# A change to a kernel

A Trainium2 kernel in raw Bass. Each change is traced through the code before it is run; then its result is given, and at the end why.

## The inputs

From the reference program:

~~~python
D_MODEL = 2048
BATCH = 1
SEQ = 256
DEPTH = 1
GRID_W = 64
CTX_LEN = 256
RWKV_HEADS = 16
RWKV_HEAD_DIM = 64
RWKV_WIDTH = RWKV_HEADS * RWKV_HEAD_DIM
DECAY_LORA = 96
ICL_LORA = 96
GATE_LORA = 64
RWKV_GN_EPS = 64e-5
GLA_HEADS = 4
GLA_KEY_DIM = 128
GLA_VAL_DIM = 256
GLA_QK_WIDTH = GLA_HEADS * GLA_KEY_DIM
GLA_V_WIDTH = GLA_HEADS * GLA_VAL_DIM
GLA_GATE_LORA = 16
GLA_TAU = 16.0
GLA_CHUNK = 64
GLA_NORM_EPS = 1e-5
D_FF_RAW = -(-8 * D_MODEL // 3)
D_FF = -(-D_FF_RAW // 256) * 256
NORM_EPS = 1e-6
RWKV_SPLITS = (RWKV_WIDTH, RWKV_WIDTH, RWKV_WIDTH, DECAY_LORA, DECAY_LORA, ICL_LORA, ICL_LORA, GATE_LORA)
GLA_SPLITS = (GLA_QK_WIDTH, GLA_QK_WIDTH, GLA_V_WIDTH, GLA_V_WIDTH, GLA_GATE_LORA, GLA_GATE_LORA)
RWKV_IN = sum(RWKV_SPLITS)
MIX_IN = RWKV_IN + sum(GLA_SPLITS)
N_IN = MIX_IN + 2 * D_MODEL
kernel_name = 'hybrid_rwkv7_gla_gated_dit_block'
~~~

The reference program's inputs, by name, type and shape:

~~~text
x: float32 [1, 256, 2048]
c: float32 [1, 2048]
ctx: float32 [1, 256, 2048]
c_ctx: float32 [2048]
ada_w: float32 [1, 2048, 12288]
ada_b: float32 [1, 12288]
norm_pre_mix: float32 [1, 2048]
norm_post_mix: float32 [1, 2048]
norm_pre_ffn: float32 [1, 2048]
norm_post_ffn: float32 [1, 2048]
w_in: float32 [1, 2048, 10720]
shift_mu: float32 [1, 3520]
rwkv_w0: float32 [1, 2, 1024]
rwkv_w2: float32 [1, 2, 96, 1024]
rwkv_a0: float32 [1, 2, 1024]
rwkv_a2: float32 [1, 2, 96, 1024]
rwkv_g2: float32 [1, 64, 1024]
rwkv_k_k: float32 [1, 1024]
rwkv_k_a: float32 [1, 1024]
rwkv_r_k: float32 [1, 16, 64]
rwkv_ln_g: float32 [1, 1024]
rwkv_ln_b: float32 [1, 1024]
w_rwkv_up: float32 [1, 1024, 2048]
gla_alpha_up: float32 [1, 2, 16, 512]
gla_alpha_b: float32 [1, 2, 512]
gla_norm_g: float32 [1, 1024]
w_gla_up: float32 [1, 1024, 2048]
w_out: float32 [1, 2048, 2048]
ffn_w_gate: float32 [1, 2048, 5632]
ffn_w_up: float32 [1, 2048, 5632]
ffn_w_down: float32 [1, 5632, 2048]
~~~

## The kernel

This version passes the check below. Parts that the changes do not touch are left out, as marked.

~~~python
import math
from contextlib import ExitStack
import concourse.bass as bass
from concourse import mybir
D = 2048
SEQ = 256
CTX = 256
GRID_W = 64
GRID_H = SEQ // GRID_W
RH, RD = 16, 64
RW = RH * RD
LORA = 96
# ... lines 13 to 17 left out
P = 128
KT = D // P
# ... lines 20 to 40 left out
COL, _n = {}, 0
for _name, _rows in PARAM_ROWS:
    COL[_name] = _n
    _n += _rows
PROWS = -(-_n // P)
# ... lines 46 to 54 left out
RAW = 4
TILE = 2048
KH = 8
# ... lines 58 to 64 left out
def hybrid_block(nc, A, out):
# ... lines 66 to 69 left out
    def sem(name):
        live.append(nc.alloc_semaphore(name=name))
        return live[-1]
# ... lines 73 to 94 left out
    def alloc(stack, name, shape, dt=f32):
        return stack.enter_context(nc.sbuf_tensor(name, shape, dt))
# ... lines 97 to 99 left out
    with top:
        ident = alloc(top, "ident", [P, P])
        ones = alloc(top, "ones", [P, P])
        head_ones = alloc(top, "head_ones", [P, P])
        prm = alloc(top, "prm", [P, PROWS * P])
        modv = alloc(top, "modv", [P, 6 * KT, 2])
        siluc = alloc(top, "siluc", [P, 2, KT])
# ... lines 107 to 109 left out
        def col(name, n=0, w=1):
            return prm[:, COL[name] + n:COL[name] + n + w]
        class Raw:
            def __init__(self, tag, slots):
                self.slots = slots
                self.landed = [nc.alloc_semaphore(name=f"{tag}_w_landed{n}") for n in range(RAW)]
            def prefetch(self, eng, n, src, shape):
                eng.dma_start(self.slots[:, n].rearrange("p (k n) -> p k n", k=shape[0]), src)\
                   .then_inc(self.landed[n], 16)
            def prefetch_all(self, eng, sources, shape):
                for n, src in enumerate(sources):
                    self.prefetch(eng, n, src, shape)
            def close(self):
                live.extend(self.landed)
        class Ring:
            def __init__(self, stack, tag, raw, before=0, prefetched=True, split=RAW, parts=(None, None)):
                self.R, self.S = RAW, split
                self.owner, self.raw, self.landed = raw, raw.slots, raw.landed
                self.landed_before, self.prefetched = 16 * before // RAW, prefetched
# ... lines 129 to 135 left out
            def load(self, eng, src, m, t, shape):
# ... lines 137 to 143 left out
                eng.dma_start(self.raw[:, s, 0:w].rearrange("p (k n) -> p k n", k=shape[0]), src)\
                   .then_inc(self.landed[s], 16)
            def load_beside(self, eng, sources, m, t):
# ... lines 147 to 149 left out
                for src, n in sources:
                    eng.dma_start(self.raw[:, s, 0:KT * wide].rearrange("p (k n) -> p k n", k=KT)[:, :, at:at + n], src)\
                       .then_inc(self.landed[s], 16)
                    at += n
            def prefetch(self, eng, tiles, sources, shape):
                for n, src in enumerate(sources):
                    t = tiles - self.R + n
                    eng.wait_ge(self.lo_odd if t % 2 else self.lo_even, t // 2 + 1)
                    self.owner.prefetch(eng, n, src, shape)
# ... lines 159 to 179 left out
                return self.i * self.per + (self.const + n)
        def halves(t, n):
            return t // 2 + n if isinstance(t, int) else t.i * (t.per // 2) + (t.const // 2 + n)
        def landings(t, before):
            if isinstance(t, int):
                return before + 16 * (t // RAW + 1)
            return t.i * (16 * t.per // RAW) + (before + 16 * (t.const // RAW + 1))
        def tile_no(i, per, const):
            return i * per + const if isinstance(i, int) else Tile(i, per, const)
        def bodies(eng, n, body, peel):
            first = 1 if peel else 0
            if peel:
                body(0)
            if n - first == 1:
                body(first)
            elif n > first:
                with eng.Fori(first, n) as i:
                    body(i)
        def mm3(pe, o, wh, wl, xh, xl, first, last):
            pe.matmul(o, wh, xh, start=first, stop=False)
            pe.matmul(o, wh, xl, start=False, stop=False)
            return pe.matmul(o, wl, xh, start=False, stop=last)
        def mm_wide(pe, o, wh, wl, x, k, first, last):
            both, hi = o.rearrange("p (a t) -> p a t", a=2), o[:, 0:SEQ]
            if first:
                pe.matmul(both, wh, x[:, :, k, :], start=True, stop=False)
                return pe.matmul(hi, wl, x[:, 0, k, :], start=False, stop=last)
            pe.matmul(hi, wl, x[:, 0, k, :], start=False, stop=False)
            return pe.matmul(both, wh, x[:, :, k, :], start=False, stop=last)
        ph_hx, ph_h = ExitStack(), ExitStack()
        tail_at = -(-nc.sbuf_base // 32) * 32
        with ph_hx:
            hx = alloc(ph_hx, "h_of_x", [P, KT, SEQ])
            late_sum = alloc(ph_hx, "late_sum", [P, LATE_N * P // 32])
            with ph_h:
                h_pair = alloc(ph_h, "h", [P, 2, KT, TOK], f32r)
                h_hi, h_lo = h_pair[:, 0], h_pair[:, 1]
                ahead_at = nc.sbuf_base
                raw = Raw("h", alloc(ph_h, "h_w_raw", [P, RAW, TILE]))
                late_at = nc.sbuf_base + 4 * (2 * RAW * TILE + 2 * SEQ)
                late_acc = nc.alloc_sbuf_tensor_at("late_acc", [P, LATE_N * P], f32, offset=late_at)
                early = EarlyLora(ph_h, locals(), A)
                gates = Gates(locals(), A)
                phase_inputs(nc, A, locals())
                end_phase()
                phase_w_in(nc, A, locals())
                raw.close()
                end_phase()
            gates.place(ph_hx)
            phase_gla(nc, A, out, locals())
            end_phase()
            phase_rwkv_pre(nc, A, out, locals())
            end_phase()
            phase_tail(nc, A, out, locals())
            end_phase()
def phase_inputs(nc, A, env):
    alloc, psum, sem, col = (env[k] for k in ("alloc", "psum", "sem", "col"))
    ident, ones, head_ones, prm, modv = (env[k] for k in ("ident", "ones", "head_ones", "prm", "modv"))
    h_hi, h_lo = env["h_hi"], env["h_lo"]
    one_minus_mu, half_mu, one_minus_ka = env["one_minus_mu"], env["half_mu"], env["one_minus_ka"]
    raw, siluc = env["raw"], env["siluc"]
    vectors = {n: A[n].rearrange("a (r p) -> (a r) p", p=P) for n in
               ("norm_pre_mix", "norm_post_mix", "norm_pre_ffn", "norm_post_ffn", "ada_b", "c",
                "rwkv_k_k", "rwkv_k_a", "rwkv_ln_g", "rwkv_ln_b", "gla_norm_g")}
    vectors["c_ctx"] = A["c_ctx"].rearrange("(r p) -> r p", p=P)
    vectors["mu"] = A["shift_mu"][:, 0:3 * RW].rearrange("a (r p) -> (a r) p", p=P)
    for n in ("rwkv_w0", "rwkv_a0", "gla_alpha_b"):
        vectors[n] = A[n].rearrange("a d (r p) -> (a d r) p", p=P)
    vectors["rwkv_r_k"] = A["rwkv_r_k"].rearrange("a (r h) k -> (a r) (h k)", h=2)
    pieces = []
    for name, rows in PARAM_ROWS:
        if name == "mu_lora":
            for n in range(5):
                w = LORA if n < 4 else GLORA
                q = COL[name] + n
                pieces.append((q // P, q % P, 1, w, A["shift_mu"][:, LORA_COLS[n]:LORA_COLS[n] + w]))
            continue
        q, at = COL[name], 0
        while at < rows:
            take = min(rows - at, P - (q + at) % P)
# ... lines 260 to 265 stand in the diff
    s_xt = [sem(f"i_tokens_landed{n}") for n in range(4)]
    s_xT = sem("i_tokens_transposed")
    s_fm = sem("i_tokens_evacuated")
    s_sq = sem("i_squares_summed")
    s_ms = sem("i_mean_squares_ready")
    s_std = sem("i_std_ready")
    s_rstd = sem("i_rstd_ready")
    s_diag = sem("i_diagonals_ready")
    s_ew = [sem(f"i_early_w_landed{n}") for n in range(2)]
    s_ehi, s_elo, s_eused = sem("i_early_w_hi"), sem("i_early_w_lo"), sem("i_early_w_used")
    early = env["early"]
    s_sig = sem("i_c_sigmoid")
    s_sc = sem("i_c_silu")
    s_used = sem("i_ada_tile_used")
    s_rowc = sem("i_ada_row_copied")
    s_modp = sem("i_ada_columns_made")
    s_modc = sem("i_ada_columns_ready")
    s_gain = sem("i_gain_ready")
    s_h = sem("i_h_ready")
    s_hh = sem("i_h_hi_ready")
    s_hl, s_hlo = sem("i_h_lo_even_ready"), sem("i_h_lo_odd_ready")
    ada = A["ada_w"].rearrange("a (k p) n -> p (a k) n", p=P)
    CW = 512
    PANELS = LATE * P // CW
    TILES = 4 * PANELS
    EARLY_LOADS = (9, 15, 22, 28)
    FIRST_EARLY = 14
    def panel(p):
        return p // 2 + PANELS // 2 * (p % 2)
    with ExitStack() as st:
        prow = alloc(st, "prow", [P, PROWS, P])
        xt = alloc(st, "xt", [P, 2, D])
# ... lines 298 to 303 stand in the diff
        diag = alloc(st, "i_diag", [P, 4, P])
        hbuf = alloc(st, "hbuf", [P, 2, TOK])
        rows = alloc(st, "ada_rows", [P, 2, CW])
        gain = alloc(st, "gain", [P, KT, 2])
        p_row = [psum(st, f"p_row{n}", CW) for n in range(2)]
        p_col = psum(st, "p_col", 512)
        p_xT = early.banks[2:4]
        e_n = early.WIDE * KT // early.GROUPS
        e_raw = [xt[:, n, 0:e_n] for n in range(2)]
        junk = fm[:].rearrange("p k t -> p (k t)")
        def low(eng, k, done_sem):
            eng.wait_ge(s_h, k + 1)
            eng.wait_ge(s_hh, k + 1)
            eng.tensor_tensor(h_lo[:, k, :], hbuf[:, k % 2, :], b32(h_hi[:, k, :]), ALU.subtract)\
               .then_inc(done_sem, 1)
        tokens = [(xt[:, 0], A["ctx"][0, 0:P, :]), (xt[:, 1], A["ctx"][0, P:2 * P, :]),
                  (x_rows[:, 0], A["x"][0, 0:P, :]), (x_rows[:, 1], A["x"][0, P:2 * P, :])]
        with nc.Block() as block:
            @block.gpsimd
            def _(pool):
                made = [0]
                def make(ins):
                    made[0] += 1
                    ins.then_inc(s_const, 1)
                    pool.wait_ge(s_const, made[0])
                make(pool.memset(prow[:], 0.0))
                make(pool.memset(ident[:], 0.0))
                make(pool.affine_select(out=ident[:], in_=ident[:], compare_op=ALU.not_equal, fill=1.0, base=0,
                                        pattern=[[-1, P]], channel_multiplier=1))
                make(pool.memset(c_cols[:], 0.0))
                make(pool.memset(ones[:], 1.0))
                make(pool.memset(sel[:], 0.0))
                for g in range(4):
                    make(pool.affine_select(out=sel[:], in_=sel[:], compare_op=ALU.not_equal, fill=1.0, base=-32 * g,
                                            pattern=[[-1, 2]], channel_multiplier=1))
                make(pool.memset(head_ones[:], 0.0))
                for b in (0, 64):
                    make(pool.memset(head_ones[b:b + 64, b:b + 64], 1.0))
                for k in range(1, KT, 2):
                    low(pool, k, s_hlo)
            @block.sync
            def _(sp):
                for n, (to, src) in enumerate(tokens):
                    sp.dma_start(to, src).then_inc(s_xt[n], 16)
                for t in range(TILES):
                    if t >= RAW:
                        sp.wait_ge(s_used, t - RAW + 1)
# ... lines 351 to 356 stand in the diff
                            sp.wait_ge(s_xT, 16)
                        if j >= 2:
                            sp.wait_ge(s_elo, j - 1)
                        early.load(sp, e_raw[j % 2], j, s_ew[j % 2])
                sources, shape = first_w_in(A)
                for n, src in enumerate(sources):
                    sp.wait_ge(s_used, TILES - RAW + 1 + n)
                    sp.dma_start(raw.slots[:, n].rearrange("p (k n) -> p k n", k=shape[0]), src)\
                      .then_inc(raw.landed[n], 16)
            @block.tensor
            def _(pe):
                pe.wait_ge(s_const, 3)
                def turn(b):
                    g, n = b // 4, b % 4
                    if b >= 2:
                        pe.wait_ge(s_fm, b - 1)
                    for f in range(4):
                        last = pe.matmul(p_xT[b % 2][:, f * P:(f + 1) * P],
                                         tokens[n][0][:, (4 * g + f) * P:(4 * g + f + 1) * P], diag[:, n, :],
                                         start=True, stop=True)
                    last.then_inc(s_xT, 1)
                def early_half(n):
                    j, half, o = n // 8, n // 4 % 2, n % 4
                    if n % 8 == 0:
                        pe.wait_ge(s_elo, j + 1)
                        pe.wait_ge(s_fm, 16)
                    if o == 0:
                        pe.wait_ge(s_hh, 4 * j + 2 * half + 2)
                        pe.wait_ge(s_hl, 2 * j + half + 1)
                        pe.wait_ge(s_hlo, 2 * j + half + 1)
                    last = early.multiply(pe, j, o, range(2 * half, 2 * half + 2))
                    if n % 8 == 7:
                        last.then_inc(s_eused, 1)
                def columns(p):
                    pe.wait_ge(s_rowc, p + 1)
                    pe.wait_ge(s_modc, p)
                    for f in range(4):
# ... lines 394 to 408 stand in the diff
                    pe.wait_ge(raw.landed[t % RAW], 16 * (t // RAW + 1))
                    for g in range(4):
# ... lines 411 to 419 stand in the diff
                        early_half(t - FIRST_EARLY)
                early_half(TILES - FIRST_EARLY)
                columns(PANELS - 1)
                for n in range(TILES - FIRST_EARLY + 1, 8 * (early.GROUPS - 1)):
                    early_half(n)
# ... lines 425 to 440 stand in the diff
                        act.wait_ge(s_eused, j - 1)
                    act.activation(early.hi[:, j % 2], e_raw[j % 2], ACT.Copy).then_inc(s_ehi, 1)
                for k in range(KT):
                    if k == KT - 4:
                        early_hi(early.GROUPS - 1)
                    if k % 4 == 0:
                        act.wait_ge(s_fm, k + 4)
                        act.wait_ge(s_gain, k // 4 + 1)
                    for v, lo in ((1, 0), (0, CTX)):
                        last = act.activation(h_hi[:, k, lo:lo + CTX], fm[:, k, lo:lo + CTX], ACT.Identity,
                                              bias=modv[:, k, v:v + 1], scale=gain[:, k, v:v + 1])
                    last.then_inc(s_hh, 1)
                    if k % 4 == 3 and k < KT - 1:
                        early_hi(k // 4)
            @block.vector
            def _(dve):
                def evac(b):
                    g, n = b // 4, b % 4
# ... lines 459 to 466 stand in the diff
                dve.reciprocal(stat[:, 1, :], stat[:, 1, :]).then_inc(s_rstd, 1)
                dve.wait_ge(s_rstd, 1)
# ... lines 469 to 483 stand in the diff
                dve.tensor_scalar(one_minus_ka[:], col("rwkv_k_a", 0, PAIRS), -1.0, 1.0, ALU.mult, ALU.add)
                def row(p):
                    dve.wait_ge(s_used, 4 * p + 4)
                    if p >= 2:
                        dve.wait_ge(s_modp, p - 1)
                    dve.tensor_copy(rows[:, p % 2, :], p_row[p % 2][:]).then_inc(s_rowc, 1)
                def mod(p):
                    at = 4 * panel(p)
                    dve.wait_ge(s_modp, p + 1)
                    dve.tensor_tensor(modv[:, at:at + 4, :], p_col[:, 0:8].rearrange("p (f v) -> p f v", v=2),
                                      col("ada_b", at, 4).unsqueeze(2).broadcast_to([P, 4, 2]), ALU.add)\
                       .then_inc(s_modc, 1)
                def group(j):
                    dve.wait_ge(s_modc, 2 * j + 2)
                    at = slice(4 * j, 4 * j + 4)
                    dve.scalar_tensor_tensor(out=gain[:, at, :], in0=modv[:, KT + 4 * j:KT + 4 * j + 4, :], scalar=1.0,
                                             in1=col("norm_pre_mix", 4 * j, 4).unsqueeze(2).broadcast_to([P, 4, 2]),
                                             op0=ALU.add, op1=ALU.mult).then_inc(s_gain, 1)
                    dve.wait_ge(s_gain, j + 1)
                    dve.wait_ge(s_fm, 16)
                    for k in range(4 * j, 4 * j + 4):
                        if k >= 2:
                            dve.wait_ge(s_hlo if k % 2 else s_hl, k // 2)
                        for v, lo in ((1, 0), (0, CTX)):
                            last = dve.tensor_scalar(hbuf[:, k % 2, lo:lo + CTX], fm[:, k, lo:lo + CTX],
                                                     gain[:, k, v:v + 1], modv[:, k, v:v + 1], ALU.mult, ALU.add)
                        last.then_inc(s_h, 1)
                        if k % 2 == 0:
                            low(dve, k, s_hl)
                def early_lo(j):
                    dve.wait_ge(s_ehi, j + 1)
# ... lines 515 to 527 stand in the diff
                    if j < 3:
                        row(2 * j + 2)
                        early_lo(j)
                    if j == 2:
                        early_lo(3)
W_IN_SEGMENTS = [(0, 4, True, T_R), (RW, 8, False, T_K), (RWKV_IN, 2, True, T_GQ),
                 (RWKV_IN + GQW, 6, False, T_GK), (RWKV_IN + 2 * GQW + GVW, 4, True, T_GG)]
GLA_GATES = 18
def first_w_in(A):
    w, c0 = A["w_in"].rearrange("a (k p) n -> p (a k) n", p=P), W_IN_SEGMENTS[0][0]
    return [w[:, KH * (m % 2):KH * (m % 2) + KH, c0 + 256 * (m // 2):c0 + 256 * (m // 2 + 1)]
            for m in range(RAW)], (KH, 256)
def phase_w_in(nc, A, env):
    alloc, psum, sem, Ring = (env[k] for k in ("alloc", "psum", "sem", "Ring"))
    h_hi, h_lo, px = env["h_hi"], env["h_lo"], env["px"]
    tile_no, bodies, mm3, mm_wide = (env[k] for k in ("tile_no", "bodies", "mm3", "mm_wide"))
    h_x = env["h_pair"][:, :, :, CTX:]
    s_low, s_hx = sem("w_in_low_half_copied"), sem("w_in_h_of_x_rejoined")
    s_early, s_ecopy = sem("w_in_lora_made"), sem("w_in_lora_copied")
    hx, early = env["hx"], env["early"]
    s_evac = sem("w_in_group_copied")
    s_out = [sem(f"w_in_group_stored{g}") for g in range(2)]
    w = A["w_in"].rearrange("a (k p) n -> p (a k) n", p=P)
    n_bodies = sum(s[1] for s in W_IN_SEGMENTS) // 2
    with ExitStack() as st:
        ring = Ring(st, "p", env["raw"], LATE * P // 512 * 4)
        low = alloc(st, "p_low", [P, 2, SEQ])
        assert nc.sbuf_base == env["late_at"]
        stage = nc.alloc_sbuf_tensor_at("stage", [P, 2, 2, TOK], f32, offset=env["late_at"] + 4 * LATE_N * P)
        late = LateModulation(st, env, A)
        pp = [psum(st, f"p_in{g}", 2 * TOK) for g in range(2)]
        def segments(eng, body):
            before, prev = 0, None
            for seg in W_IN_SEGMENTS:
                n = seg[1] // 2
                bodies(eng, n, lambda i: body(seg, i, before, prev), True)
                prev = (seg, n - 1, before)
                before += n
            return prev
        def start(i, before):
            return isinstance(i, int) and i + before == 0
        def toks(seg):
            return slice(CTX, TOK) if seg[2] else slice(0, TOK)
        def wide_before(b):
            at = n = 0
            for seg in W_IN_SEGMENTS:
                if at >= b:
                    break
                n += seg[1] // 2 if seg[2] else 0
                at += seg[1] // 2
            return n
        with nc.Block() as block:
            @block.sync
            def _(sp):
                def body(seg, i, before, prev):
                    for m in range(4):
                        src = w[:, KH * (m % 2):KH * (m % 2) + KH, bass.ds(i * 512 + (seg[0] + 256 * (m // 2)), 256)]
                        ring.load(sp, src, m, tile_no(i, 4, m + 4 * before), (KH, 256))
                        if m < 3 and not (isinstance(i, int) and i == 0):
                            late.load(sp, seg, i, 2 * m + 2, 2 * m + 4, 1)
                        elif m < 3 and prev:
                            late.load(sp, prev[0], prev[1], 2 * m + 2, 2 * m + 4)
                        elif m == 3:
                            late.load(sp, seg, i, 0, 2)
                segments(sp, body)
                env["gates"].load_ahead(sp, ring, 4 * n_bodies)
            @block.scalar
            def _(act):
                def store_lora(n):
                    act.wait_ge(s_ecopy, n + 1)
                    act.dma_start(lora_rows(px, P * n, LORA_WIDE[n]), stage[0:LORA_WIDE[n], n % 2, n // 2, :])\
                       .then_inc(s_out[n % 2], 16)
                def store(seg, i, before, g, back=0):
                    act.wait_ge(s_evac, i * 2 + (2 * (before - back) + g + 1))
                    act.dma_start(px[bass.ds(i * 4 + (seg[3] + 2 * g - 4 * back), 2), :, toks(seg)]
                                  .rearrange("f p t -> p f t"), stage[:, g, :, toks(seg)]).then_inc(s_out[g], 16)
                def body(seg, i, before, prev):
                    for m in range(4):
                        ring.split_hi(act, m, tile_no(i, 4, m + 4 * before))
                        if m == 1 and not (isinstance(i, int) and i == 0):
# ... lines 608 to 724 left out
class LateModulation:
    def __init__(self, st, env, A):
        assert sorted(LATE_ORDER) == [(k, cg) for k in range(KT) for cg in range(LATE_N * P // LATE_CW)]
        alloc, sem = env["alloc"], env["sem"]
        self.w = A["ada_w"].rearrange("a (k p) n -> p (a k) n", p=P)
        self.c, self.acc = env["siluc"], env["late_acc"]
# ... lines 731 to 771 left out
        nc, self.alloc = env["nc"], env["alloc"]
# ... lines 773 to 833 left out
def phase_rwkv_pre(nc, A, out, env):
    alloc, psum, sem, col, px = (env[k] for k in ("alloc", "psum", "sem", "col", "px"))
# ... lines 836 to 860 left out
    with ExitStack() as st:
# ... lines 862 to 895 left out
        with nc.Block() as block:
# ... lines 897 to 981 left out
            def _(act):
# ... lines 983 to 989 left out
                act.activation(lx[0:GLORA, 4, :], lx[0:GLORA, 4, :], ACT.Sigmoid).then_inc(s_lact, 1)
# ... lines 991 to 1008 left out
                for j in range(PAIRS):
# ... lines 1010 to 1020 left out
                    for d in range(2):
                        for w, name in enumerate(("rwkv_w0", "rwkv_a0")):
                            act.wait_ge(s_z, 4 * j + 2 * d + w + 1)
                            act.activation(sg[:, b, w, d, :], pz[2 * w + d][:], ACT.Sigmoid,
# ... lines 1025 to 1121 left out
def phase_rwkv_scan(nc, A, out, env, y_sum, yb, raw):
    alloc, psum, sem = (env[k] for k in ("alloc", "psum", "sem"))
# ... lines 1124 to 1131 left out
    with ExitStack() as st:
# ... lines 1133 to 1136 left out
        eye = env["ident"]
# ... lines 1138 to 1158 left out
        S = pair_of("S", [U8, C])
# ... lines 1160 to 1226 left out
        with nc.Block() as block:
# ... lines 1228 to 1256 left out
            def _(dve):
# ... lines 1258 to 1299 left out
                def turn(c, d, l, src):
                    dve.transpose(turned[d][:], src).then_inc(sm("turned", d), 1)
                    dve.wait_ge(sm("turned", d), c * GROW + (l + 1))
                    dve.tensor_tensor(quads(step[d][:]), quads(turned[d][:]), mask(LEVEL + l, d), ALU.mult)\
                       .then_inc(sm("step", d), 1)
                def stage(c, d, l):
                    dve.wait_ge(sm("step", d), c * GROW + l)
                    dve.wait_ge(sm("level", d), c * GROW + l)
                    turn(c, d, l, narrow(level(d, l - 1)))
# ... lines 1309 to 1333 left out
                def open_(c, d):
# ... lines 1335 to 1337 left out
                    turn(c, d, 0, first[d][:])
# ... lines 1339 to 1471 left out
            def _(pe):
# ... lines 1473 to 1535 left out
                def grow(c, d, l):
# ... lines 1537 to 1543 left out
                    src, of = (grown, held(l - 1)) if l else (first, tok)
                    for j, h in UNITS:
                        last = pe.matmul(placed(l)(level(d, l), j, h), of(step[d], j, h), of(src[d], j, h),
# ... lines 1547 to 1648 left out
def phase_gla(nc, A, out, env):
    alloc, psum, sem, col, px = (env[k] for k in ("alloc", "psum", "sem", "col", "px"))
    ident, ones, yb_d = (env[k] for k in ("ident", "ones", "yb_d"))
    BT = SEQ // P
    LEVELS = 8
    VT = GVW // P
    (s_w, s_lx, s_q, s_k, s_v, s_g, s_zero, s_z, s_zc, s_abs, s_exp, s_ln, s_la, s_b, s_qp, s_kp, s_vp, s_vt, s_vtc,
     s_be, s_bx, s_kc, s_kt, s_ktc, s_S, s_Sc, s_qb, s_qbm, s_diff, s_e, s_Q, s_K, s_att, s_sel, s_sel2, s_o, s_oc,
     s_osq, s_oss, s_std, s_sqrt, s_rec, s_sig, s_silu, s_yb1, s_yb, s_st, s_v2, s_mask) = \
# ... lines 1658 to 1669 left out
    with ExitStack() as st:
# ... lines 1671 to 1686 left out
        S = [alloc(st, f"g_S{d}", [P, GH, GV]) for d in range(2)]
# ... lines 1688 to 1705 left out
        with nc.Block() as block:
# ... lines 1707 to 1743 left out
            def _(act):
# ... lines 1745 to 1810 left out
                act.activation(vp[:], gr[:], ACT.Sigmoid).then_inc(s_sig, 1)
# ... lines 1812 to 1814 left out
            def _(dve):
# ... lines 1816 to 1821 left out
                dve.tensor_reduce(fold[:], ident[:].rearrange("p (b j) -> p j b", j=32).unsqueeze(1)
# ... lines 1823 to 1892 left out
                select(LEVELS, ident[:].bitcast(mybir.dt.uint32).unsqueeze(1).broadcast_to([P, GH, P]))
# ... lines 1894 to 1898 left out
                dve.wait_ge(s_sig, 1)
# ... lines 1900 to 1917 left out
            def _(pe):
# ... lines 1919 to 1928 left out
                for n in range(2 * VT * BT // 4):
# ... lines 1930 to 1937 left out
                    for f in range(4):
                        src = vr[:, f0 + f, blk * P:(blk + 1) * P] if blk < BT else vp[:, f0 + f, (blk - BT) * P:(blk - BT + 1) * P]
                        last = pe.transpose(pl[n % 4][:, f * P:(f + 1) * P], src, ident[:])
                    last.then_inc(s_vt, 1)
                pe.wait_ge(s_vtc, 2 * VT * BT // 4)
                for d in range(2):
# ... lines 1944 to 1947 left out
                    for n in range(2):
                        for i in range(4):
                            h, b = 2 * n + i // 2, i % 2
                            last = pe.transpose(pl[n][:, i * P:(i + 1) * P], kc[:, h, b * P:(b + 1) * P], ident[:])
# ... lines 1952 to 2014 left out
def first_merge(A):
    return [weights(A["w_gla_up"])[:, :, 256 * n:256 * n + 256] for n in range(RAW)], (KH, 256)
def first_ffn_up(A):
    return [weights(A["ffn_w_gate"])[:, KQ * n:KQ * (n + 1), 0:512] for n in range(RAW)], (KQ, 512)
def first_ffn_down(A):
    w = weights(A["ffn_w_down"])
    return [w[:, n:n + 1, :] for n in range(RAW)], (1, TILE)
def phase_mix(nc, A, out, env, y, ya, yb, m, h2, hid, slots, raw, place):
    psum, sem, Ring, col, ident, ones = (env[k] for k in ("psum", "sem", "Ring", "col", "ident", "ones"))
# ... lines 2024 to 2030 left out
    s_sig, s_low, s_sum, s_gated, s_m, s_hi, s_lo = (sem(f"m_{n}") for n in (
        "sigmoid", "low_half_copied", "summed", "gated", "merged", "hi", "lo"))
    s_gcol, s_gcst, s_row, s_x, s_o, s_osq, s_og, s_ms_sum, s_ms, s_std, s_r, s_x1, s_x1sq, s_diag, s_T, s_hb, s_hhi, s_hlo0, s_hlo1, s_h0 = (sem(f"o_{n}") for n in (
# ... lines 2034 to 2049 left out
    m_lo_ring = place("m_w_lo", 32, [P, RAW, TILE], f32r)
# ... lines 2051 to 2056 left out
    row = place("o_gain_row", 64, [P, D])
# ... lines 2058 to 2085 left out
    with ExitStack() as st:
# ... lines 2087 to 2104 left out
        with nc.Block() as block:
            @block.sync
            def _(sp):
# ... lines 2108 to 2121 left out
                for t in range(RAW, 2 * NT):
# ... lines 2123 to 2125 left out
                for t in range(2 * NT, 2 * NT + KT):
# ... lines 2127 to 2130 left out
                    if k == 6:
# ... lines 2132 to 2134 left out
                        sp.dma_start(row[:], row_d[0:1, :].broadcast_to([P, D])).then_inc(s_row, 16)
# ... lines 2136 to 2143 left out
                for t in range(RAW, ND):
                    dring.load(sp, wd[:, t:t + 1, :], t, t, (1, TILE))
                    if t == RAW + 2:
# ... lines 2147 to 2153 left out
            def _(act):
# ... lines 2155 to 2159 left out
                def sigmoid(t):
                    act.wait_ge(s_g[t % 2], 16 * (t // 2 + 1))
                    act.activation(gate[:, t % 2], gate[:, t % 2], ACT.Sigmoid).then_inc(s_sig, 1)
# ... lines 2163 to 2251 left out
                def gate_sigmoid(n, b):
# ... lines 2253 to 2255 left out
                    act.activation(sig[:, b], pg[b][:], ACT.Sigmoid).then_inc(s_fsig, 1)
# ... lines 2257 to 2306 left out
            def _(dve):
# ... lines 2308 to 2313 left out
                def gate_b(t):
# ... lines 2315 to 2318 left out
                    dve.wait_ge(s_sig, t + 1)
                    dve.tensor_tensor(gated[:, at, :], gated[:, at, :], gate[:, t % 2], ALU.mult).then_inc(s_gated, 1)
                def gate_a(n):
# ... lines 2322 to 2325 left out
                    dve.wait_ge(s_sig, t + 1)
# ... lines 2327 to 2390 left out
                def unit_rows(b):
                    rstd(2 + b)
                    dve.tensor_scalar(diag[:, b, :], ident[:], stat[:, 2 + b, 4:5], None, ALU.mult).then_inc(s_diag, 1)
# ... lines 2394 to 2396 left out
                def gained(n):
# ... lines 2398 to 2400 left out
                    dve.tensor_tensor(og[:, n % 4, :], po[n][:], row[:, cols(n)], ALU.mult).then_inc(s_og, 1)
# ... lines 2402 to 2515 left out
            def _(pe):
                def up_half(t, v):
                    if t >= 2:
                        pe.wait_ge(s_sum, t - 1)
                    s = t % RAW
# ... lines 2521 to 2548 left out
                def product(k, b, c, part, low, first=False, stop=False):
                    w = ring.lo if low else ring.hi
                    return pe.matmul(po[4 * b + c][:], m[:, part, k, b * P:(b + 1) * P],
                                     w[:, k % RAW, 512 * c:512 * c + 512], start=first, stop=stop)
                for k in range(KT - RAW):
                    ring.wait_split(pe, k % RAW, 2 * NT + k)
# ... lines 2555 to 2571 left out
                for k in range(KT - RAW, KT - 2):
                    ring.wait_split(pe, k % RAW, 2 * NT + k)
                    for c in range(4):
                        three(k, 0, c)
                def turn(b):
                    pe.wait_ge(s_diag, b + 1)
                    if b:
                        pe.wait_ge(s_hb, KT)
                    for k in range(KT):
                        last = pe.matmul(pT[k // 4][:, k % 4 * P:(k % 4 + 1) * P], x[:, b, k * P:(k + 1) * P], diag[:, b, :],
                                         start=True, stop=True)
                        if k % 4 == 3:
                            last.then_inc(s_T, 1)
                for b in range(2):
                    for c in range(4):
                        if (b, c) == (1, 3):
                            turn(0)
                        for k in range(KT - 2 if b == 0 else KT - RAW, KT):
                            if b == 0 and c == 0:
                                ring.wait_split(pe, k % RAW, 2 * NT + k)
# ... lines 2592 to 2600 left out
                def turn_hidden(n, b):
                    pe.wait_ge(s_fb, n * 2 + (b + 1))
                    for f in range(4):
                        last = pe.transpose(ph[b][:, f * P:(f + 1) * P], tg[:, b, f * P:(f + 1) * P], ident[:])
                    last.then_inc(s_fT, 1)
                pe.wait_ge(s_og, 5)
                for n in range(4):
                    if n == 3:
                        turn(1)
# ... lines 2610 to 2678 left out
def phase_tail(nc, A, out, env):
    alloc, end_phase = env["alloc"], env["end_phase"]
    tail_at, gates = env["tail_at"], env["gates"]
    base = tail_at + 64 * 1024
    with ExitStack() as st_room:
# ... lines 2684 to 2687 left out
        raw = env["Raw"]("t", place("t_w_raw", -32, [P, RAW, TILE]))
        slots = h2[:].rearrange("p a k t -> p (a k t)").rearrange("p (s n) -> p s n", s=RAW)
# ... lines 2690 to 2699 left out
def scan_masks():
# ... lines 2701 to 2703 left out
    def joins(src, dst, l, back):
        src_half, dst_half = (1, 0) if back else (0, 1)
        return (src >> l + 1 == dst >> l + 1) & (src >> l & 1 == src_half) & (dst >> l & 1 == dst_half)
# ... lines 2707 to 2748 left out
~~~

## The check

Each version is built for the chip and then run in the instruction-level simulator with its race detector on. The run must end, and the outputs must be finite and agree with the reference within bounds. A version can fail by a data race, a semaphore race, a deadlock, NaN or inf, wrong values, a read of memory that it has not written, or a refusal by the build. The simulator fills memory that was never written with NaN and refuses most reads of bytes that still belong to an earlier tile. The race detector takes semaphore waits and drains, with what follows from them, as order. Queue order serves between TensorE's matmuls and transposes, except in the row-tile case below; on another engine it does not order a compute instruction's write after an earlier compute instruction's read, whatever the distance. It also counts as data races, when nothing orders them, two engines on one PSUM bank and 32-partition quadrant, reads included; two matmuls from different row tiles of one tiling mode into one bank and quadrant; and two Pool instructions in which different Q7 cores both read or both write the same 16 partitions, the cores being counted from each operand's start partition. A wait on an engine's compute instruction covers its earlier compute instructions. Most reads of SBUF or PSUM bytes last written under another tensor's name are refused, padding included.

## Change 1, to the kernel above

~~~diff
--- before.py
+++ after.py
@@ -260,6 +260,7 @@
             pieces.append(((q + at) // P, (q + at) % P, take, P, vectors[name][at:at + take, :]))
             at += take
     s_const = sem("i_constants_made")
+    s_crow, s_cT, s_ccol = (sem(f"i_c_{n}") for n in ("rows_landed", "transposed", "columns_copied"))
     s_prow = sem("i_param_rows_landed")
     s_prmT = sem("i_params_transposed")
     s_prm = sem("i_params_ready")
@@ -298,6 +299,11 @@
         fm = alloc(st, "fm", [P, KT, TOK])
         c_cols = alloc(st, "c_cols", [P, KT, 32])
         sigc = alloc(st, "sigc", [P, 2 * KT])
+        ccol = alloc(st, "c_columns", [P, 2 * KT])
+        C_ROW = COL["c"] % P
+        c_rows = prow[C_ROW:C_ROW + 2 * KT, COL["c"] // P, :]
+        c_pieces = [p for p in pieces if p[0] == COL["c"] // P and C_ROW <= p[1] < C_ROW + 2 * KT]
+        other_pieces = [p for p in pieces if not (p[0] == COL["c"] // P and C_ROW <= p[1] < C_ROW + 2 * KT)]
         sel = alloc(st, "sel", [P, 2])
         x_rows = env["hx"][:].rearrange("p k t -> p (k t)").rearrange("p (n d) -> p n d", n=2)
         stat = alloc(st, "i_stat", [P, 2, 4])
@@ -351,6 +357,10 @@
                     at = panel(t // 4) * CW
                     sp.dma_start(raw.slots[:, t % RAW].rearrange("p (k n) -> p k n", k=4),
                                  ada[:, 4 * (t % 4):4 * (t % 4) + 4, at:at + CW]).then_inc(raw.landed[t % RAW], 16)
+                    if t == RAW - 1:
+                        sp.wait_ge(s_const, 1)
+                        for tile, row, n, w, piece in other_pieces:
+                            sp.dma_start(prow[row:row + n, tile, 0:w], piece).then_inc(s_prow, 16)
                     if t in EARLY_LOADS:
                         j = EARLY_LOADS.index(t)
                         if j == 0:
@@ -394,15 +404,8 @@
                         last = pe.matmul(p_col[:, 2 * f:2 * f + 2], rows[:, p % 2, f * P:(f + 1) * P], sel[:],
                                          start=True, stop=True)
                     last.then_inc(s_modp, 1)
-                pe.wait_ge(s_prow, 16 * len(pieces))
-                for r in range(PROWS):
-                    last = pe.transpose(p_col[:, r * P:(r + 1) * P], prow[:, r, :], ident[:])
-                last.then_inc(s_prmT, 1)
-                pe.wait_ge(s_diag, 4)
-                for b in range(2):
-                    turn(b)
-                pe.wait_ge(s_const, 10)
-                pe.wait_ge(s_prm, 1)
+                pe.wait_ge(s_crow, 16 * len(c_pieces))
+                pe.transpose(p_col[:, 0:2 * KT], c_rows, ident[C_ROW:C_ROW + 2 * KT, C_ROW:C_ROW + 2 * KT]).then_inc(s_cT, 1)
                 pe.wait_ge(s_sc, 1)
                 for t in range(TILES):
                     p, q = t // 4, t % 4
@@ -411,9 +414,17 @@
                         last = pe.matmul(p_row[p % 2][32 * g:32 * g + 32, :], c_cols[:, 4 * q + g, :],
                                          raw.slots[:, t % RAW, g * CW:(g + 1) * CW], start=q == 0, stop=q == 3)
                     last.then_inc(s_used, 1)
-                    if t < 7:
-                        for b in range(2 + 2 * t, 4 + 2 * t):
+                    if t == 0:
+                        pe.wait_ge(s_diag, 4)
+                    if t < 8:
+                        for b in range(2 * t, 2 * t + 2):
                             turn(b)
+                    if t == 3:
+                        pe.wait_ge(s_const, 10)
+                        pe.wait_ge(s_prow, 16 * len(other_pieces))
+                        for r in range(PROWS):
+                            last = pe.transpose(p_col[:, r * P:(r + 1) * P], prow[:, r, :], ident[:])
+                        last.then_inc(s_prmT, 1)
                     if q == 1 and p:
                         columns(p - 1)
                     if t >= FIRST_EARLY:
@@ -425,16 +436,19 @@
             @block.scalar
             def _(act):
                 act.wait_ge(s_const, 1)
-                for tile, row, n, w, src in pieces:
-                    act.dma_start(prow[row:row + n, tile, 0:w], src).then_inc(s_prow, 16)
-                for n in range(4):
+                for tile, row, n, w, src in c_pieces:
+                    act.dma_start(prow[row:row + n, tile, 0:w], src).then_inc(s_crow, 16)
+                def token_square(n):
                     act.wait_ge(s_xt[n], 16)
                     act.activation(junk[:, n * D:(n + 1) * D], tokens[n][0], ACT.Square, accum_out=stat[:, 0, n:n + 1])\
                        .then_inc(s_sq, 1)
+                token_square(0)
+                act.wait_ge(s_ccol, 1)
+                act.activation(sigc[:], ccol[:], ACT.Sigmoid).then_inc(s_sig, 1)
+                for n in range(1, 4):
+                    token_square(n)
                 act.wait_ge(s_ms, 1)
                 act.activation(stat[:, 1, :], stat[:, 1, :], ACT.Sqrt).then_inc(s_std, 1)
-                act.wait_ge(s_prm, 1)
-                act.activation(sigc[:], prm[:, COL["c"]:COL["c"] + 2 * KT], ACT.Sigmoid).then_inc(s_sig, 1)
                 def early_hi(j):
                     act.wait_ge(s_ew[j % 2], 32 * (j // 2 + 1))
                     if j >= 2:
@@ -459,8 +473,14 @@
                     dve.wait_ge(s_xT, b + 1)
                     dve.tensor_copy(fm[:, 4 * g:4 * g + 4, n * P:(n + 1) * P],
                                     p_xT[b % 2][:].rearrange("p (f t) -> p f t", f=4)).then_inc(s_fm, 1)
-                dve.wait_ge(s_prmT, 1)
-                dve.tensor_copy(prm[:], p_col[:, 0:PROWS * P]).then_inc(s_prm, 1)
+                dve.wait_ge(s_cT, 1)
+                dve.tensor_copy(ccol[:], p_col[:, 0:2 * KT]).then_inc(s_ccol, 1)
+                dve.wait_ge(s_sig, 1)
+                dve.wait_ge(s_ccol, 1)
+                dve.tensor_tensor(siluc[:].rearrange("p v k -> p (v k)"), ccol[:], sigc[:], ALU.mult)
+                dve.wait_ge(s_const, 4)
+                dve.tensor_tensor(c_cols[:, :, 0:2].rearrange("p k v -> p v k"), ccol[:].rearrange("p (v k) -> p v k", v=2),
+                                  sigc[:].rearrange("p (v k) -> p v k", v=2), ALU.mult).then_inc(s_sc, 1)
                 dve.wait_ge(s_sq, 4)
                 dve.tensor_scalar(stat[:, 1, :], stat[:, 0, :], 1.0 / D, NORM_EPS, ALU.mult, ALU.add).then_inc(s_ms, 1)
                 dve.wait_ge(s_std, 1)
@@ -469,15 +489,11 @@
                 dve.wait_ge(s_const, 3)
                 for n in range(4):
                     dve.tensor_scalar(diag[:, n, :], ident[:], stat[:, 1, n:n + 1], None, ALU.mult).then_inc(s_diag, 1)
+                for b in range(8):
+                    evac(b)
+                dve.wait_ge(s_prmT, 1)
+                dve.tensor_copy(prm[:], p_col[:, 0:PROWS * P]).then_inc(s_prm, 1)
                 dve.wait_ge(s_prm, 1)
-                dve.wait_ge(s_sig, 1)
-                c = prm[:, COL["c"]:COL["c"] + 2 * KT]
-                dve.tensor_tensor(siluc[:].rearrange("p v k -> p (v k)"), c, sigc[:], ALU.mult)
-                dve.wait_ge(s_const, 4)
-                dve.tensor_tensor(c_cols[:, :, 0:2].rearrange("p k v -> p v k"), c.rearrange("p (v k) -> p v k", v=2),
-                                  sigc[:].rearrange("p (v k) -> p v k", v=2), ALU.mult).then_inc(s_sc, 1)
-                for b in range(10):
-                    evac(b)
                 mu = prm[:, COL["mu"]:COL["mu"] + 29]
                 dve.tensor_scalar(one_minus_mu[:], mu, -1.0, 1.0, ALU.mult, ALU.add)
                 dve.tensor_scalar(half_mu[:], mu, 0.5, None, ALU.mult)
@@ -515,13 +531,13 @@
                     dve.tensor_tensor(early.lo[:, j % 2], e_raw[j % 2], b32(early.hi[:, j % 2]), ALU.subtract)\
                        .then_inc(s_elo, 1)
                 row(0)
-                for b in range(10, 14):
+                for b in range(8, 12):
                     evac(b)
                 for j in range(4):
                     mod(2 * j)
                     if j == 0:
-                        evac(14)
-                        evac(15)
+                        for b in range(12, 16):
+                            evac(b)
                     row(2 * j + 1)
                     mod(2 * j + 1)
                     group(j)
~~~

### Trace

1. The hunks, in order.
 a. Three semaphores are added: `s_crow`, `s_cT`, `s_ccol`.
 b. SBUF tensor `ccol` [128, 32] is added, with a view `c_rows` of `prow` and the list `pieces` split into `c_pieces` and `other_pieces`.
 c. SP issues `other_pieces` after ada tile 3, on `s_prow`.
 d. PE: the up-front transposes of all `prow` become one transpose of `c_rows` into `p_col[:, 0:32]`.
 e. PE: turns 0 to 15 are spread over t = 0 to 7, and the `prow` transposes move to t = 3.
 f. ACT loads only `c_pieces`, and the sigmoid reads `ccol` between token squares 0 and 1.
 g. DVE copies `ccol`, forms `siluc` and `c_cols` early, runs evac 0 to 7, then copies `prm`.
 h. DVE: the evac ranges after `row(0)` become 8 to 11 and 12 to 15.

2. Semaphores of hunk a. `s_crow` rises by 16 per c piece from ACT's queue, and PE waits for the full `16 * len(c_pieces)`. `s_prow` now gets only `other_pieces`, and PE waits for `16 * len(other_pieces)`. Each waits for its total, so no partial count of several DMAs is trusted. The split is by complementary conditions, so no piece is lost or sent twice.

3. Space for `ccol`: 32 fp32 is 128 bytes per partition. A sum in bytes, where sizes can be inferred: three [P,P] tensors 1536, `prm` 1536 with PROWS = 3, `modv` 768, `siluc` 128, the three small parameter tensors about 288, `hx` 16384, `late_sum` about 1024, `h_pair` 65536, `raw` 32768. That gives 119968. The phase adds `prow` 1536, `xt` 16384, `fm` 32768, `c_cols` 2048, `sigc` 128, `ccol` 128, `sel` and `stat` 64, `diag` 2048, `hbuf` 4096, `rows` 4096, `gain` 128, together 63424. The estimate is 183392, `late_acc` and `EarlyLora` not counted. `EarlyLora` is left out, so the total is not firm. On the inferred sizes the phase's 63424 bytes fit, narrowly, into the 67584 between `raw` and `late_at`.

4. Is the c transpose legal? `c_rows` starts at partition `C_ROW`, and the Trainium skill's TensorE page has the row tile follow the operands' start at 0, 32, 64 or 96. `ident[C_ROW:C_ROW+32, C_ROW:C_ROW+32]` starts at the same partition and is a 32 by 32 identity. The output is [128, 32], within one bank. `PARAM_ROWS` is left out. If it follows the order of `vectors` (four norms of 16, `ada_b` of 96, then c), COL["c"] is 160 and `C_ROW` is 32, which is legal and does not cross a tile. That c and c_ctx adjoin is shown by the removed read `prm[:, COL["c"]:COL["c"] + 2 * KT]`. No printed line contradicts the alignment, but none proves it.

5. Who writes `c_rows` and the identity first? Pool makes `prow` at `s_const` 1, and `ident` is finished at 3. ACT waits 1 before the c DMAs; PE waits 3 and then `s_crow`. The SP DMAs wait 1 also, and touch other rows, so they may run beside the transpose. At t = 3 PE has waited on both semaphores, so every row of `prow` is written, with the memset supplying zeros for short LORA pieces.

6. Startup chain for a cycle. ACT issues c DMAs, does `token_square(0)`, waits `s_ccol`. PE waits `s_crow`, transposes, incs `s_cT`. DVE waits `s_cT`, copies, incs `s_ccol`. ACT does the sigmoid, incs `s_sig`. DVE waits `s_sig`, its own `s_ccol`, and `s_const` 4, writes `c_cols` and incs `s_sc`. PE proceeds. ACT then does squares 1 to 3, so `s_sq` reaches 4, then `s_ms`, `s_std`, `s_rstd`, `s_diag`. No link points back.

7. Does removing PE's wait on `s_const` 10 before t = 0 expose `c_cols`? All 32 columns are read at t = 0. The memset is the fourth Pool make. DVE waited for 4 before its write, and PE's `pe.wait_ge(s_sc, 1)` follows that, so the zeros are ordered too. `sel` is first read in `columns(0)` at t = 5, after the wait for 10 at t = 3.

8. First turns. At t = 0 PE incs `s_used` to 1, waits `s_diag` 4, and does turns 0 and 1. At t = 1, turns 2 and 3 need `s_fm` 1 and 2; at t = 3, turns 6 and 7 need 5 and 6. DVE's evac 0 to 7 need `s_xT` 1 to 8, all produced by the end of t = 3's turns. PE then issues the `prow` transposes and incs `s_prmT`, for which DVE waits next. SP issues `other_pieces` after loading tile 3, without needing `s_used`. No cycle.

9. Middle turns. At t = 4, turns 8 and 9 need `s_fm` 7 and 8, already reached. DVE copies `prm`, then `row(0)` needs `s_used` 4, given at t = 3. Evac 8 to 11 need `s_xT` 9 to 12. At t = 5, turns 10 and 11 need `s_fm` 9 and 10, then `columns(0)` needs `s_rowc` 1. At t = 6, turns 12 and 13 need 11 and 12, which evac 10 and 11 give.

10. Last turns. DVE's `mod(0)` needs `s_modp` 1 from t = 5. At t = 7 PE incs `s_used` to 8, then turn 14 needs `s_fm` 13 and turn 15 needs 14, which evac 12 and 13 give once `mod(0)` is done. Evac 14 and 15 follow, then `row(1)` needs `s_used` 8. `columns(1)` at t = 9 needs `s_rowc` 2 and `s_modc` 1. SP at t = 9 waits `s_xT` 16; PE reaches it with tiles 0 to 7, all loaded earlier. The chain closes.

11. Bank `p_col` has four successive uses. The c transpose is read by DVE before `s_sc`, which PE awaits before any other `p_col` write. The t = 3 transposes are read by the `prm` copy. `columns(0)` overwrites columns 0 to 7: does it wait for that copy? It waits `s_rowc` 1, and `row(0)` stands after the copy on DVE, so a wait on it covers the copy. PE's wait for `s_sc` also keeps the small row tile of the c transpose apart from later full-array writes. `p_xT` is held by `s_fm` b-1, and `p_row[0]` at t = 8 by `columns(0)`.

12. Does moved work expose `fm`, which `junk` overlays? Evac 0 follows turn 0, which follows `s_diag` 4, hence `s_sq` 4. All junk writes are earlier. `xt` reuse by `e_raw` still waits for `s_xT` 16.

13. Readers of `prm`: DVE keeps `dve.wait_ge(s_prm, 1)` before `mu`, and `mod` and `group` follow on the same engine. ACT no longer reads `prm`, and PE no longer needs it. `siluc` has no increment, but the next DVE op carries `s_sc`, and its readers are in later phases. In SP, the loop variables `tile`, `row`, `n`, `w` are local and do not disturb `t` or the DVE function `row`.

14. Nothing printed fails. The riskiest access is `columns(0)` overwriting `p_col` after the late `prm` copy, closed by `pe.wait_ge(s_rowc, p + 1)`. What remains is the unseen alignment of `C_ROW` and the narrow space. The forecast is a pass.

Verdict before the run: it passes the check (chance of passing: 84 in 100).

### Result

The version passed the check. It also gave the right result on a Trainium2 chip.

## Why change 1 passed

A near version failed with a data race:

~~~text
RaceCondition: Single-core race (core 0)
WRITE(prow) without proper synchronization with prior op WRITE(prow) which is Pool instruction #5, but this WRITE is only synchronized with Pool instructions through #4. The current op is SDMA packets on HWDGE queue of SP (qSPDynamicHW) engines 0,1,2,3,4,5,6,7,8,9,10,11,12,13,14,15 (#8 on engine 0).
Prior Instruction I-55 :  PL Memset out=[dt.float32@prow_set:[[384, 128], [1, 384]]] mode=Const constant=0  update:S[i_constants_made]++1
[cut]
~~~

From that version to this one:

~~~diff
--- before.py
+++ after.py
@@ -359,4 +359,5 @@
                                  ada[:, 4 * (t % 4):4 * (t % 4) + 4, at:at + CW]).then_inc(raw.landed[t % RAW], 16)
                     if t == RAW - 1:
+                        sp.wait_ge(s_const, 1)
                         for tile, row, n, w, piece in other_pieces:
                             sp.dma_start(prow[row:row + n, tile, 0:w], piece).then_inc(s_prow, 16)
~~~

`prow` is where it could most easily have broken. Pool zeroes it as its first constant, `make(pool.memset(prow[:], 0.0))`, and DMAs then fill its rows. Before the change every piece went out on ACT's queue, below `act.wait_ge(s_const, 1)`. The change moves `other_pieces` to SP, a queue that this wait does not cover. SP carries its own `sp.wait_ge(s_const, 1)` before the loop, and that line orders the memset before each DMA.

The near version lacks only that line. Its message names a WRITE of `prow` on SP's queue `qSPDynamicHW` against Pool instruction #5, the memset I-55 that raises `i_constants_made`. The write was synchronized with Pool only through #4. The DMA at fault is likely the first `other_pieces` transfer, since SP writes `prow` nowhere else in the printed code. The four earlier ada loads and the token loads give SP no order with Pool. The deciding rule comes from the check and the message: the detector takes semaphore waits, with what follows from them, as order. On a chip, a late memset could zero landed parameter rows; no run of the near version on a chip is shown.

PE is covered afterwards by `pe.wait_ge(s_prow, 16 * len(other_pieces))`, so its transposes read landed rows.

The trace in hindsight. The forecast was right. Step 5 decided it: "the SP DMAs wait 1 also" names the order whose absence the near version shows as a race, although step 14 ranks the `p_col` overwrite as the riskier access.

Step 9 is false where it says turns 8 and 9 need `s_fm` 7 and 8, "already reached": PE had waited only for 6 by t = 3, and evac 6 and 7 raise 7 and 8 after that trip's turns. They do come, so no cycle follows. Step 11 counts four uses of `p_col` but names only three kinds, and `columns` reuses the bank once per panel; the order it argues still holds.

Steps 3 and 4 rested on left-out lines, the sizes in `EarlyLora` and the order of `PARAM_ROWS`. The build and the run settle both doubts: the space fits and the `c_rows` operands are accepted. The message's 384 columns confirm PROWS = 3.

To carry over. When DMAs into a buffer that another engine first clears are moved to a different issuing queue, check that the new queue has its own wait for the clear, or another wait from which the clear follows, because the wait on the old queue does not by itself order it.
